# Expert matmuls with 128-column stationary operands: new layout for the split activations and the bias selectors

A Trainium2 kernel in raw Bass, reviewed for correctness before it was run.

## The reference

~~~python
import jax, jax.numpy as jnp
from jax import lax
import numpy as np
D_MODEL = 1024
BATCH = 1
SEQ = 512
DEPTH = 1
HEAD_DIM = 64
MIX_WIDTH = D_MODEL
RWKV_WIDTH = MIX_WIDTH // 2
FOX_WIDTH = MIX_WIDTH - RWKV_WIDTH
RWKV_HEADS = RWKV_WIDTH // HEAD_DIM
FOX_HEADS = FOX_WIDTH // HEAD_DIM
DECAY_LORA = 64
AAA_LORA = 64
GATE_LORA = 128
RWKV_IN = 3 * RWKV_WIDTH + DECAY_LORA + AAA_LORA + GATE_LORA
FOX_IN = 3 * FOX_WIDTH + FOX_HEADS
IN_WIDTH = RWKV_IN + FOX_IN
RWKV_SPLITS = [RWKV_WIDTH, 2 * RWKV_WIDTH, 3 * RWKV_WIDTH,
               3 * RWKV_WIDTH + DECAY_LORA, 3 * RWKV_WIDTH + DECAY_LORA + AAA_LORA]
FOX_SPLITS = [FOX_WIDTH, 2 * FOX_WIDTH, 3 * FOX_WIDTH]
Q_BLOCK = 128
N_EXPERTS = 32
TOP_K = 4
D_FF = D_MODEL
MOE_BLOCK = 128
SWIGLU_ALPHA = 1.702
SWIGLU_LIMIT = 7.0
RMS_EPS = 1e-5
RWKV_GN_EPS = 64e-5
kernel_name = "hymba_rwkv7_fox_moe_layer"
def rms_norm(x, g, eps=RMS_EPS):
    xf = x.astype(jnp.float32)
    y = xf * lax.rsqrt(jnp.mean(xf * xf, axis=-1, keepdims=True) + eps)
    return (y * g.astype(jnp.float32)).astype(x.dtype)
def rwkv7_group(u, mu, w0, w_up, a0, a_up, g_up, k_k, k_a, r_k, ln_w, ln_b):
    B, T, _ = u.shape
    H, N = RWKV_HEADS, HEAD_DIM
    u = u.astype(jnp.float32)
    u_prev = jnp.pad(u[:, :-1], ((0, 0), (1, 0), (0, 0)))
    u = u + (u_prev - u) * mu
    r, k, v, wl, al, gl = jnp.split(u, RWKV_SPLITS, axis=-1)
    w = -jax.nn.softplus(-(w0 + jnp.tanh(wl) @ w_up)) - 0.5
    decay = jnp.exp(-jnp.exp(w))
    a = jax.nn.sigmoid(a0 + al @ a_up)
    g = jax.nn.sigmoid(gl) @ g_up
    kk = (k * k_k).reshape(B, T, H, N)
    kk = kk / jnp.maximum(jnp.sqrt(jnp.sum(kk * kk, axis=-1, keepdims=True)), 1e-12)
    k = k * (1.0 + (a - 1.0) * k_a)
    r, k, v, decay, a = (t.reshape(B, T, H, N) for t in (r, k, v, decay, a))
    def step(S, inp):
        r_t, w_t, k_t, v_t, kk_t, a_t = inp
        s_kk = jnp.einsum('bhvk,bhk->bhv', S, kk_t)
        S = (S * w_t[:, :, None, :]
             - s_kk[..., None] * (kk_t * a_t)[:, :, None, :]
             + v_t[..., None] * k_t[:, :, None, :])
        return S, jnp.einsum('bhvk,bhk->bhv', S, r_t)
    S0 = jnp.zeros((B, H, N, N), jnp.float32)
    seq_inputs = tuple(jnp.moveaxis(t, 1, 0) for t in (r, decay, k, v, kk, a))
    _, y = lax.scan(step, S0, seq_inputs)
    y = jnp.moveaxis(y, 0, 1)
    mean = jnp.mean(y, axis=-1, keepdims=True)
    var = jnp.mean(jnp.square(y - mean), axis=-1, keepdims=True)
    y = ((y - mean) * lax.rsqrt(var + RWKV_GN_EPS)).reshape(B, T, RWKV_WIDTH) * ln_w + ln_b
    bonus = jnp.sum(r * k * r_k, axis=-1, keepdims=True) * v
    return (y + bonus.reshape(B, T, RWKV_WIDTH)) * g
def fox_group(u, f_bias, out_g):
    B, T, _ = u.shape
    H, Dh = FOX_HEADS, HEAD_DIM
    q, k, v, fl = jnp.split(u.astype(jnp.float32), FOX_SPLITS, axis=-1)
    q = q.reshape(B, T, H, Dh) * (Dh ** -0.5)
    k = k.reshape(B, T, H, Dh)
    v = v.reshape(B, T, H, Dh)
    log_f = jax.nn.log_sigmoid(fl + f_bias)
    c = jnp.transpose(jnp.cumsum(log_f, axis=1), (0, 2, 1))
    key_pos = jnp.arange(T)
    def query_block(i):
        start = i * Q_BLOCK
        qb = lax.dynamic_slice_in_dim(q, start, Q_BLOCK, axis=1)
        cb = lax.dynamic_slice_in_dim(c, start, Q_BLOCK, axis=2)
        s = jnp.einsum('bqhd,bkhd->bhqk', qb, k) + cb[..., :, None] - c[..., None, :]
        q_pos = start + jnp.arange(Q_BLOCK)
        s = jnp.where(key_pos[None, :] <= q_pos[:, None], s, -jnp.inf)
        p = jax.nn.softmax(s, axis=-1)
        return jnp.einsum('bhqk,bkhd->bqhd', p, v)
    o = lax.map(query_block, jnp.arange(T // Q_BLOCK))
    o = jnp.transpose(o, (1, 0, 2, 3, 4)).reshape(B, T, H, Dh)
    o = o * lax.rsqrt(jnp.mean(o * o, axis=-1, keepdims=True) + RMS_EPS)
    return o.reshape(B, T, FOX_WIDTH) * out_g
def clamped_swiglu(h):
    glu, lin = h[..., ::2], h[..., 1::2]
    glu = jnp.minimum(glu, SWIGLU_LIMIT)
    lin = jnp.clip(lin, -SWIGLU_LIMIT, SWIGLU_LIMIT)
    return glu * jax.nn.sigmoid(SWIGLU_ALPHA * glu) * (lin + 1.0)
def moe_ffn(h, router_w, router_b, w1, b1, w2, b2):
    B, T, D = h.shape
    n_tok = B * T
    n_slots = n_tok * TOP_K
    xt = h.reshape(n_tok, D)
    logits = (xt @ router_w + router_b).astype(jnp.float32)
    top_val, top_idx = lax.top_k(logits, TOP_K)
    gates = jax.nn.softmax(top_val, axis=-1)
    flat_e = top_idx.reshape(-1)
    order = jnp.argsort(flat_e)
    sorted_e = flat_e[order]
    sorted_tok = (order // TOP_K).astype(jnp.int32)
    sorted_gate = gates.reshape(-1)[order]
    sizes = jnp.bincount(flat_e, length=N_EXPERTS).astype(jnp.int32)
    padded = (sizes + MOE_BLOCK - 1) // MOE_BLOCK * MOE_BLOCK
    starts = jnp.cumsum(sizes) - sizes
    pad_ends = jnp.cumsum(padded)
    pad_starts = pad_ends - padded
    dest = pad_starts[sorted_e] + jnp.arange(n_slots, dtype=jnp.int32) - starts[sorted_e]
    n_pad = n_slots + N_EXPERTS * MOE_BLOCK
    n_blocks = n_pad // MOE_BLOCK
    slot_tok = jnp.zeros((n_pad,), jnp.int32).at[dest].set(sorted_tok)
    slot_gate = jnp.zeros((n_pad,), jnp.float32).at[dest].set(sorted_gate)
    block_start = jnp.arange(n_blocks, dtype=jnp.int32) * MOE_BLOCK
    block_e = jnp.minimum(jnp.searchsorted(pad_ends, block_start, side='right'), N_EXPERTS - 1)
    def expert_block(args):
        tok, gate, e = args
        hid = xt[tok] @ w1[e] + b1[e]
        out = clamped_swiglu(hid) @ w2[e] + b2[e]
        return out * gate[:, None].astype(out.dtype)
    outs = lax.map(expert_block, (slot_tok.reshape(n_blocks, MOE_BLOCK),
                                  slot_gate.reshape(n_blocks, MOE_BLOCK), block_e))
    y = jnp.zeros((n_tok, D), outs.dtype).at[slot_tok].add(outs.reshape(n_pad, D))
    return y.reshape(B, T, D).astype(h.dtype)
def setup_inputs(seed: int = 0) -> dict:
    key = jax.random.key(seed)
    ks = jax.random.split(key, 25)
    L = DEPTH
    f32 = jnp.float32
    def nrm(k, shape, scale):
        return scale * jax.random.normal(k, shape, f32)
    return {
        "x": jax.random.normal(ks[0], (BATCH, SEQ, D_MODEL), f32),
        "attn_norm_g": 1.0 + nrm(ks[1], (L, D_MODEL), 0.02),
        "w_in": nrm(ks[2], (L, D_MODEL, IN_WIDTH), D_MODEL ** -0.5),
        "rwkv_mu": jax.random.uniform(ks[3], (L, RWKV_IN), f32),
        "rwkv_w0": jax.random.uniform(ks[4], (L, RWKV_WIDTH), f32, -6.0, -0.5),
        "rwkv_w_up": nrm(ks[5], (L, DECAY_LORA, RWKV_WIDTH), 0.5 * DECAY_LORA ** -0.5),
        "rwkv_a0": nrm(ks[6], (L, RWKV_WIDTH), 0.5),
        "rwkv_a_up": nrm(ks[7], (L, AAA_LORA, RWKV_WIDTH), AAA_LORA ** -0.5),
        "rwkv_g_up": nrm(ks[8], (L, GATE_LORA, RWKV_WIDTH), GATE_LORA ** -0.5),
        "rwkv_k_k": 0.85 + nrm(ks[9], (L, RWKV_WIDTH), 0.02),
        "rwkv_k_a": 1.0 + nrm(ks[10], (L, RWKV_WIDTH), 0.02),
        "rwkv_r_k": nrm(ks[11], (L, RWKV_HEADS, HEAD_DIM), 0.1),
        "rwkv_ln_w": 1.0 + nrm(ks[12], (L, RWKV_WIDTH), 0.02),
        "rwkv_ln_b": nrm(ks[13], (L, RWKV_WIDTH), 0.01),
        "fox_f_bias": jax.random.uniform(ks[14], (L, FOX_HEADS), f32, 1.0, 4.0),
        "fox_out_g": 1.0 + nrm(ks[15], (L, FOX_WIDTH), 0.02),
        "w_out": nrm(ks[16], (L, MIX_WIDTH, D_MODEL), MIX_WIDTH ** -0.5),
        "ffn_norm_g": 1.0 + nrm(ks[17], (L, D_MODEL), 0.02),
        "router_w": nrm(ks[18], (L, D_MODEL, N_EXPERTS), D_MODEL ** -0.5),
        "router_b": nrm(ks[19], (L, N_EXPERTS), 0.01),
        "expert_w1": nrm(ks[20], (L, N_EXPERTS, D_MODEL, 2 * D_FF), D_MODEL ** -0.5),
        "expert_b1": nrm(ks[21], (L, N_EXPERTS, 2 * D_FF), 0.01),
        "expert_w2": nrm(ks[22], (L, N_EXPERTS, D_FF, D_MODEL), D_FF ** -0.5),
        "expert_b2": nrm(ks[23], (L, N_EXPERTS, D_MODEL), 0.01),
        "final_norm_g": 1.0 + nrm(ks[24], (D_MODEL,), 0.02),
    }
def reference(x, attn_norm_g, w_in, rwkv_mu, rwkv_w0, rwkv_w_up, rwkv_a0, rwkv_a_up,
              rwkv_g_up, rwkv_k_k, rwkv_k_a, rwkv_r_k, rwkv_ln_w, rwkv_ln_b,
              fox_f_bias, fox_out_g, w_out, ffn_norm_g, router_w, router_b,
              expert_w1, expert_b1, expert_w2, expert_b2, final_norm_g):
    for l in range(DEPTH):
        h = rms_norm(x, attn_norm_g[l])
        u = h @ w_in[l]
        y_rwkv = rwkv7_group(u[..., :RWKV_IN], rwkv_mu[l], rwkv_w0[l], rwkv_w_up[l],
                             rwkv_a0[l], rwkv_a_up[l], rwkv_g_up[l], rwkv_k_k[l],
                             rwkv_k_a[l], rwkv_r_k[l], rwkv_ln_w[l], rwkv_ln_b[l])
        y_fox = fox_group(u[..., RWKV_IN:], fox_f_bias[l], fox_out_g[l])
        mix = jnp.concatenate([y_rwkv.astype(x.dtype), y_fox.astype(x.dtype)], axis=-1)
        x = x + mix @ w_out[l]
        x = x + moe_ffn(rms_norm(x, ffn_norm_g[l]), router_w[l], router_b[l],
                        expert_w1[l], expert_b1[l], expert_w2[l], expert_b2[l])
    return rms_norm(x, final_norm_g)
_drawn_inputs = setup_inputs
def setup_inputs(seed=0):
    import zlib
    import numpy as np
    out = dict(_drawn_inputs(seed))
    spreads = {}
    factors = {'rwkv_w_up': 2.772,
     'rwkv_k_k': 3.683,
     'rwkv_ln_w': 3.328,
     'rwkv_ln_b': 6.506,
     'expert_b1': 8.0,
     'expert_b2': 8.0,
     'final_norm_g': 2.852}
    for name, (base, spread) in spreads.items():
        noise = np.random.default_rng([zlib.crc32(name.encode()), seed]).standard_normal(out[name].shape)
        drawn = base * np.exp(spread * noise) if base else spread * noise
        out[name] = __import__('jax').numpy.asarray(drawn.astype(out[name].dtype))
    for name, factor in factors.items():
        out[name] = (out[name] * factor).astype(out[name].dtype)
    return out
~~~

## The kernel before

This version passed the check below.

Parts that the change does not touch are left out, as marked.

~~~python
import concourse.bass as bass
from concourse import mybir
from contextlib import ExitStack
import math
def hymba_layer(nc, x, attn_norm_g, w_in, mu, w0, w_up, a0, a_up, g_up, k_k, k_a, r_k, ln_w, ln_b,
                f_bias, out_g, w_out, ffn_norm_g, router_w, router_b, w1, b1, w2, b2, final_norm_g, out):
    f32 = mybir.dt.float32
    f32r = mybir.dt.float32r
    bf16 = mybir.dt.bfloat16
    i32 = mybir.dt.int32
    u32 = mybir.dt.uint32
    ALU = mybir.AluOpType
    ACT = mybir.ActivationFunctionType
    AX = mybir.AxisListType.X
    P = 128
    T, D = x.shape[1], x.shape[2]
    TT, KT = T // P, D // P
    H, N = r_k.shape[1], r_k.shape[2]
    HW = H * N
    JT = HW // P
    LORA = w_up.shape[1]
    C = P
    NC = T // C
    MID = C // 2
    FOX0 = 3 * HW + 2 * LORA + g_up.shape[1]
    E, F2 = router_w.shape[2], w1.shape[3]
    FT = F2 // 2 // P
    TOPK = 4
    NS = 96
    EXTRA = -(-T // NS) - 1
    NOVF = 22
    assert NOVF >= T * TOPK // NS and NOVF % 2 == 0
    NB = E + NOVF
    CH = 6
    CW = 512
    W1C = F2 // CW
    W1U, W2U = KT, FT // 2
    UNITS = W1U + W2U
    FIRST = UNITS - W1U
    RAW, HI, LO = 6, 4, 3
    assert UNITS % RAW == 0 and UNITS % HI == 0 and UNITS % LO == 0
    GLU_TOP = 7.0 / (1.0 + math.exp(-1.702 * 7.0))
    NPOS = NS * (EXTRA + 1)
    assert NOVF + 2 <= E - 4
    KAPPA = 0.6065306597126334
    LEVELS = 7
    LOW = 4
    DB = 1 << LOW
    ND = C // DB
    RMS_EPS, GN_EPS = 1e-5, 64e-5
    SPARE = P
    slot_tokens = nc.dram_tensor("slot_tokens", [NPOS * E, 2], i32).ap()
    diag_in = nc.dram_tensor("diag_in", [JT, ND, 2 * NC, DB, DB], f32).ap()
    diag_out = nc.dram_tensor("diag_out", [2, ND, NC * H // 2, DB, DB], f32).ap()
    h2_rows = nc.dram_tensor("h2_rows", [T + SPARE, D], f32).ap()
    x_sum = nc.dram_tensor("x_sum", [T + SPARE, D], f32).ap()
    ctx = ExitStack()
    with ctx:
        end_of = {}
        def sb(name, shape, dt=f32):
            tensor = ctx.enter_context(nc.sbuf_tensor(name, shape, dt))
            end_of[name] = nc.sbuf_base
            return tensor
        def rounded(name, owner, owner_words, first_word, shape):
            return nc.alloc_sbuf_tensor_at(name, shape, f32r, offset=end_of[owner] - 4 * (owner_words - first_word))
        def sem(name):
            return ctx.enter_context(nc.semaphore(name))
# ... lines 68 to 70 left out
        AR = sb("AR", [P, JT, NC, 2 * C])
        BK = sb("BK", [P, JT, NC, 2 * C])
# ... lines 73 to 81 left out
        G = region(slot_flat[5], 0, TT * HW).rearrange("p (t c) -> p t c", t=TT)
# ... lines 83 to 108 left out
        CT = region(slot_flat[4], JT * T, 2 * H * C).rearrange("p (q h t) -> p q h t", q=2, h=H)
        XT = region(slot_flat[2], 0, NC * H * C).rearrange("p (f q h t) -> p q f h t", f=2, q=NC, h=H // 2)
        qkf = qk[:, :, :, :].rearrange("p a j t -> p (a j t)")
        L_all = s3.rearrange("p (j m t) -> p j m t", j=JT, m=2 * NC)
        L_moved = region(hT[:, :, :].rearrange("p k t -> p (k t)"), 0, 2 * H * C)
        L_halves = [m.rearrange("p (j q g t) -> p q j g t", j=JT // 2, q=NC, g=2) for m in (region(s3, 0, 2 * H * C), L_moved)]
        fv2 = slot_flat[5]
        Lf, CTf, XTf = region(s3, 0, 2 * H * C), region(slot_flat[4], JT * T, 2 * H * C), slot_flat[2]
        def per_chunk(usual, last):
            return [usual] * (NC - 1) + [last]
        KAR = per_chunk(*(region(m, 0, H * 2 * C).rearrange("p (h t) -> p h t", h=H) for m in (qkf, CTf)))
        BR = per_chunk(*(region(m, o, H * C).rearrange("p (h t) -> p h t", h=H) for m, o in ((qkf, 2 * H * C), (Lf, 0))))
        MV = per_chunk(region(qkf, 3 * H * C + HW, HW), region(Lf, H * C + HW, HW))
# ... lines 122 to 125 left out
        U = per_chunk(region(fv2, TT * HW + 2 * HW, HW), region(XTf, HW, HW))
        sbf = shiftbuf[:, :, :].rearrange("p b t -> p (b t)")
        V = [region(sbf, HW, HW), region(sbf, 0, HW)]
        Yc = region(s3, 2 * H * C, HW)
        Yq = region(s3, 2 * H * C + HW, HW)
        ST = region(s3, 2 * H * C + 2 * HW, JT * P).rearrange("p (j v) -> p j v", j=JT)
        STc = region(s3, 2 * H * C + 3 * HW, JT * N).rearrange("p (j v) -> p j v", j=JT)
        STt = region(s3, 2 * H * C + 3 * HW + JT * N, JT * N).rearrange("p (j v) -> p j v", j=JT)
        ARf = AR[:, :, :, :].rearrange("p j c t -> p (j c t)")
        BKf = BK[:, :, :, :].rearrange("p j c t -> p (j c t)")
        hTf = hT[:, :, :].rearrange("p k t -> p (k t)")
        hrow = region(BKf, 0, 2 * D).rearrange("p (b d) -> p b d", b=2)
        h2row = region(slot_flat[3], 0, TT * D).rearrange("p (t d) -> p t d", t=TT)
        junk = region(ARf, 0, D)
        g1row = region(ARf, D, D)
        squares = region(BKf, 2 * D, D)
        xg = region(ARf, 0, 2 * D).rearrange("p (b d) -> p b d", b=2)
        act = region(ARf, 2 * D, FT * P)
        glu_t = [region(ARf, 3 * D + p * CW, CW) for p in range(2)]
        lin_t = [region(sbf, p * CW, CW) for p in range(2)]
        g2row = region(ARf, 3 * D, D)
        sig = region(BKf, 0, 2 * CW).rearrange("p (b s) -> p b s", b=2)
        BW = JT * NC * 2 * C
        x_hi, x_lo = (rounded(f"x_{nm}", "BK", BW, o, [P, KT, NS]) for nm, o in (("hi", 3 * CW), ("lo", 3 * CW + KT * NS)))
        a_hi = rounded("a_hi", "BK", BW, 3072, [P, FT, NS])
        sel = rounded("sel", "BK", BW, 3072 + FT * NS, [P, 2, NS])
        a_lo = rounded("a_lo", "hT", BW, 3 * D, [P, FT, NS])
        b1r = rounded("b1r", "qk", BW, 2 * D, [P, F2])
        raw = [slots[:, 2 + r // 2, r % 2 * 4:r % 2 * 4 + 4, :] for r in range(RAW)]
        w_hi = [rounded(f"hi{r}", "slots", CH * S4, r * S4 // 2, [P, 4, CW]) for r in range(HI)]
        w_lo = [rounded(f"lo{r}", "slots", CH * S4, (10 + r) * S4 // 2, [P, 4, CW]) for r in range(2)]
        w_lo.append(rounded("lo2", "qk", BW, 0, [P, 4, CW]))
        onehot = region(BKf, 0, TT * TOPK * E).rearrange("p (t k e) -> p t k e", t=TT, e=E)
        slotk = region(BKf, CW, TT * TOPK * E).rearrange("p (t k e) -> p t k e", t=TT, e=E)
        gatesT = rounded("gatesT", "BK", BW, 2 * CW, [3 * E, T])
        b2r = rounded("b2r", "xs", TT * D, 0, [3 * E, D])
        b2_rows = [xs[:, 1, :], xs[:, 2, :], xs[:, 3, :], region(hTf, 2048, D)]
        slot0 = region(sbf, 0, TT * NS).rearrange("p (t s) -> p t s", t=TT)
        ob = region(hTf, 0, 2 * D).rearrange("p (b d) -> p b d", b=2)
        gfin = region(hTf, 2048, D)
        outb = [region(hTf, 3072, D), region(hTf, 0, D), region(hTf, D, D), region(ARf, 2 * D, D)]
        biasrows = region(ARf, 0, F2)
        VR = {}
        vrow = 0
        for nm, src in (("g1", attn_norm_g), ("mu", mu), ("w0", w0), ("a0", a0), ("kk", k_k), ("ka", k_a),
                        ("rk", r_k), ("og", out_g), ("g2", ffn_norm_g)):
            n = 1
            for d in src.shape:
                n *= d
            VR[nm] = (vrow, n // P)
            vrow += n // P
        vec_rows = sb("vec_rows", [vrow, P])
        vecT = sb("vecT", [P, vrow + JT])
        def vec(nm, j=None):
            a, n = VR[nm]
            return vecT[:, a:a + n] if j is None else vecT[:, a + j:a + j + 1]
        one_minus_ka = vecT[:, vrow:vrow + JT]
        lnw = sb("lnw", [P, HW])
        lnb = sb("lnb", [P, HW])
        rw = sb("rw", [P, KT, E])
        rb = sb("rb", [P, E])
        expert_row = sb("expert_row", [P, E])
        fb = sb("fb", [H, 1])
        wff = sb("wff", [P, KT, H])
        ident = sb("ident", [P, P])
        blk = sb("blk", [P, P])
        OFF = (TT - 1) * P
# ... lines 193 to 195 left out
        DW = 2 * DB * DB
# ... lines 197 to 260 left out
        banks = ctx.enter_context(nc.psum_tensor("banks", [P, 8, 512], f32))
# ... lines 262 to 383 left out
        U_ORDER = [12, 13, 14, 15, 0, 1, 2, 3, 4, 5, 6, 7, 8, 9, 10, 11, 16, 17, 18, 19, 20, 21, 22, 23, 24, 25]
        L_BEHIND = [19, 21, 23, 24]
# ... lines 386 to 418 left out
        FOX_STEPS = len(units) + 6
        FOX_ALONE = 4
# ... lines 421 to 519 left out
        def _(sp):
            sp.dma_start(xs[:, 0, :], x[0, 0:P, :]).then_inc(x_in[0], 16)
            sp.dma_start(g1row, attn_norm_g.to_broadcast([P, D])).then_inc(g1_in, 16)
            for tt in range(1, TT):
                sp.dma_start(xs[:, tt, :], x[0, tt * P:(tt + 1) * P, :]).then_inc(x_in[tt], 16)
# ... lines 525 to 539 left out
            sp.dma_start(gup, g_up[0]).then_inc(small_in, 16)
            sp.dma_start(lnw[:, :], ln_w.to_broadcast([P, HW])).then_inc(small_in, 16)
            sp.dma_start(lnb[:, :], ln_b.to_broadcast([P, HW])).then_inc(small_in, 16)
            sp.dma_start(rw[:, :, :], router_w[0].rearrange("(k p) e -> p k e", p=P)).then_inc(small_in, 16)
            sp.dma_start(rb[:, :], router_b.to_broadcast([P, E])).then_inc(small_in, 16)
            sp.dma_start(fb[:, :], f_bias[0].rearrange("(h a) -> h a", a=1)).then_inc(small_in, 16)
            for n in range(2, len(U_ORDER) // 2):
# ... lines 547 to 577 left out
            for half in range(2):
# ... lines 579 to 583 left out
                else:
                    filled(sp, "XT", TT - 1, LEVELS - 1, 1)
                sp.dma_start(slots[:, half], w_out_v[:, :, half * CW:(half + 1) * CW]).then_inc(w_out_loaded[half], 16)
            filled(sp, "Y", TT - 1)
            sp.dma_start(g2row, ffn_norm_g.to_broadcast([P, D])).then_inc(g2_in, 16)
            for g in range(2):
                sp.dma_start(biasrows[g * E:(g + 1) * E, :], b1[0]).then_inc(bias_in, 16)
                for n in range(3):
                    sp.dma_start(b2_half[g][n * E:(n + 1) * E], b2[0, :, g * CW:(g + 1) * CW]).then_inc(bias_in, 16)
            filled(sp, "yT", TT - 1)
            emptied(sp, "Y", TT - 1)
# ... lines 595 to 653 left out
        def _(pool):
# ... lines 655 to 795 left out
            def gather(b, q, reused=True):
                if reused:
                    pool.wait_ge(xt_full, b)
                    pool.sem_inc(waited, 1)
                nc.gpsimd.tensor_copy(idx[:, q:q + 1], idx_all[:, bass.ds(b, 1), 0]).then_inc(idx_copied, 1)
                pool.wait_ge(idx_copied, b)
                pool.sem_inc(waited, 1)
                pool.indirect_dma_start(xg[0:NS, q, :], None, h2_rows,
                                        bass.IndirectOffsetOnAxis(ap=idx[:, q:q + 1], axis=0))\
                    .then_inc(xg_loaded[q], 16)
            def add_rows(i, q, b, first=False):
                if first and q == 0:
                    pool.wait_ge(b2_in, 16 * TT)
                    pool.wait_ge(store_done[0], 16)
                nc.gpsimd.tensor_copy(idy[:, q:q + 1], idx_all[:, bass.ds(b, 1), 0]).then_inc(idy_copied, 1)
                pool.wait_ge(idy_copied, b + 2)
                pool.wait_ge(y_scaled, b + 2)
# ... lines 813 to 829 left out
            def overflow_tokens(j, q, counted):
                nc.gpsimd.tensor_copy(ovf_col[:, q:q + 1], ovf_at[:, bass.ds(j, 1)]).then_inc(ovf_offset, 1)
                pool.wait_ge(ovf_offset, counted)
                pool.sem_inc(waited, 1)
                pool.indirect_dma_start(ovf_pair[:, q, :], None, slot_tokens,
                                        bass.IndirectOffsetOnAxis(ap=ovf_col[:, q:q + 1], axis=0)).then_inc(ovf_in, 16)
                pool.wait_ge(ovf_in, counted * 16)
                nc.gpsimd.tensor_copy(idx_all[:, bass.ds(j + E, 1), :], ovf_pair[:, q:q + 1, :]).then_inc(ovf_placed, 1)
                pool.wait_ge(ovf_placed, counted)
                pool.sem_inc(waited, 1)
# ... lines 840 to 863 left out
        def _(act):
# ... lines 865 to 877 left out
            def h_high_part(tt):
                for half in range(2):
                    filled(act, "hT", tt, half)
                    nc.scalar.copy(h_hi[:, half * 4:half * 4 + 4, tt * P:(tt + 1) * P],
                                   bank[plan[("hT", tt, half)][0]].rearrange("p (k t) -> p k t", k=4)).then_inc(h_hi_ready, 1)
            def w_in_high_part(n):
                act.wait_ge(w_in_loaded[n // 2 % 2], 16 * (n // 4 + 1))
# ... lines 885 to 913 left out
            for i, m in enumerate(U_ORDER):
# ... lines 915 to 944 left out
                if m == 3:
                    act.wait_ge(consts_ready, 3)
                    for nm, dst, bias in (("z", decay_s, "w0"), ("a", aT, "a0")):
                        for j in range(JT):
                            filled(act, nm, j)
                            nc.scalar.activation(dst[:, j, :], bank[plan[(nm, j)][0]][:, :], ACT.Sigmoid,
                                                 bias=vec(bias, j)).then_inc(free_of((nm, j)), 1)
                if m == 11:
                    for tt in range(TT):
# ... lines 954 to 1005 left out
            for st in rwkv_stages:
# ... lines 1007 to 1027 left out
                elif kind == "o":
# ... lines 1029 to 1033 left out
                    if st == ("o", 2, 1):
# ... lines 1035 to 1038 left out
                        for half in range(2):
                            nc.scalar.copy(b2r[:, half * CW:(half + 1) * CW], b2_half[half]).then_inc(b2_split, 1)
                    if st == ("o", 2, 0):
                        act.wait_ge(bias_raised, 1)
                        act.wait_ge(bias_zeroed, 1)
                        nc.scalar.copy(b1r[:, :], biasrows).then_inc(bias_split, 1)
                    if st[2] == 1:
                        emptied(act, "o", tt, 1)
# ... lines 1047 to 1071 left out
                elif kind == "yT":
                    if tt == 0:
                        act.wait_ge(ct_ready, 2 * NC * (LEVELS - LOW))
                    move(st, hT[:, 0:JT, tt * P:(tt + 1) * P], ps.rearrange("p (j t) -> p j t", j=JT))
            def x_high(b, first=False):
                act.wait_ge(xt_full, b + 2)
                nc.scalar.copy(x_hi[:, :, :].rearrange("p (b k) s -> p b k s", b=2), first_turned if first else turned)\
                    .then_inc(x_hi_ready, 1)
            def act_high(b):
                act.wait_ge(at_full, b + 1)
                nc.scalar.copy(a_hi[:, :, :].rearrange("p (b k) s -> p b k s", b=2), turned).then_inc(a_hi_ready, 1)
            def scale_rows(q, b, stores, i, n_after):
                act.wait_ge(store_done[q], stores * 16)
                wait_used(act, i, n_after)
                nc.scalar.mul(ob[0:NS, q, :].rearrange("p (h f) -> p h f", h=2), y_banks,
                              slot_gates[:, bass.ds(b, 1)]).then_inc(y_scaled, 1)
            def sigmoid(i, n, b, p):
                wait_used(act, i, n + 4 * p + 3)
# ... lines 1090 to 1145 left out
            with act.Fori(E // 2, NB // 2) as i:
                with act.If(i < npairs):
                    for q in range(2):
# ... lines 1149 to 1157 left out
                        scale_rows(q, b, i + 1, i, n + UNITS - 1)
            act.dma_start(gfin, final_norm_g.rearrange("(a d) -> a d", a=1).to_broadcast([P, D])).then_inc(gfin_in, 16)
            step(nc.scalar.activation(fst[:, 0:1], eps[:, 0:1], ACT.Sqrt))
            for tt in range(TT):
# ... lines 1162 to 1165 left out
        def _(pe):
# ... lines 1167 to 1332 left out
            for st in rwkv_stages:
# ... lines 1334 to 1474 left out
                elif kind == "lg":
# ... lines 1476 to 1478 left out
                    for k in range(KT):
                        if k == 4:
                            emptied(pe, "h2T", tt, 1)
                        ins = nc.tensor.matmul(ps[:, 0:E], hT[:, k, turned_in(tt)], rw[:, k, :],
                                               start=(k == 0), stop=(k == KT - 1))
                    end(ins, *st)
            for b in range(6):
# ... lines 1486 to 1492 left out
            def b2_product(tt):
                if tt == 0:
                    pe.wait_ge(gatesT_split, 2)
                else:
                    pe.wait_ge(b2_taken, tt)
                for half in range(2):
                    ins = nc.tensor.matmul(bank[6 + half][:, :], gatesT[:, tt * P:(tt + 1) * P],
                                           b2r[:, half * CW:(half + 1) * CW], start=True, stop=True)
                ins.then_inc(b2_full, 1)
            def x_transposes(b, q, n):
                pe.wait_ge(xg_loaded[q], n * 16 + 16 * q)
                for k in range(KT):
                    ins = nc.tensor.transpose(bank[k // 4][:, (k % 4) * NS:(k % 4 + 1) * NS],
                                              xg[0:NS, q, k * P:(k + 1) * P], ident[0:NS, 0:NS])
                ins.then_inc(xt_full, 1)
            def three_products(out, x_h, x_l, w_h, w_l, last, first=False):
                nc.tensor.matmul(out, x_h, w_l, start=first, stop=False)
                nc.tensor.matmul(out, x_h, w_h, start=False, stop=False)
                return nc.tensor.matmul(out, x_l, w_h, start=False, stop=last)
            def w1_unit(i, n, u, q):
                wait_lo(pe, i, n)
                half = u // 4
                if u % 4 == 0:
                    for c in range(2 * half, 2 * half + 2):
                        nc.tensor.matmul(bank[2 + c][0:NS, :], sel[:, q, :], b1r[:, c * CW:(c + 1) * CW], start=True, stop=False)
                for k2 in range(2):
                    k = u % 4 * 2 + k2
                    for c in range(2):
                        ins = three_products(bank[2 + 2 * half + c][0:NS, :], x_hi[:, k, :], x_lo[:, k, :],
                                             w_hi[n % HI][:, 2 * k2 + c, :], w_lo[n % LO][:, 2 * k2 + c, :], k == KT - 1)
                ins.then_inc(unit_used, 1)
            def w2_unit(i, n, j):
                wait_lo(pe, i, n)
                for k in range(2):
                    f = 2 * j + k
                    for h in range(2):
                        ins = three_products(bank[6 + h][0:NS, :], a_hi[:, f, :], a_lo[:, f, :],
                                             w_hi[n % HI][:, 2 * k + h, :], w_lo[n % LO][:, 2 * k + h, :], f == FT - 1, f == 0)
                ins.then_inc(unit_used, 1)
            def act_transposes(b):
                pe.wait_ge(act_ready, b * 2 + 2)
                for f in range(FT):
                    ins = nc.tensor.transpose(bank[f // 4][:, (f % 4) * NS:(f % 4 + 1) * NS], act[0:NS, f * P:(f + 1) * P],
                                              ident[0:NS, 0:NS])
                ins.then_inc(at_full, 1)
            def block_work(i, q, overflow=False):
                b = i * 2 + q
                pe.wait_ge(x_lo_ready, b + 1)
                pe.wait_ge(sel_set, b + 1)
                pe.wait_ge(hid_free, b * 2 - 1)
                for k in range(W1U):
                    if k == 4:
                        pe.wait_ge(hid_free, b * 2)
                        if overflow:
                            pe.wait_ge(tables_ready, 1)
                    w1_unit(i, q * UNITS + k, k, q)
                    if k == 0 and overflow:
                        pe.wait_ge(hid_free, b * 2)
# ... lines 1551 to 1619 left out
        def _(dve):
# ... lines 1621 to 1650 left out
            def split_transposed(tt):
                for half in range(2):
                    dve.wait_ge(h_hi_ready, 2 * tt + half + 1)
                    k = slice(half * 4, half * 4 + 4)
                    tensor_tensor(h_lo[:, k, tt * P:(tt + 1) * P],
                                  bank[plan[("hT", tt, half)][0]].rearrange("p (k t) -> p k t", k=4),
                                  h_hi[:, k, tt * P:(tt + 1) * P], ALU.subtract).then_inc(free_of(("hT", tt, half)), 1)
                    emptied(dve, "hT", tt, half)
                    dve.sem_inc(h_lo_ready, 1)
# ... lines 1660 to 1696 left out
            for nth, m in enumerate(rwkv_order):
# ... lines 1698 to 1730 left out
                step(tensor_tensor(dend[:, j, 0:NC - 1], dc[:, 0:NC - 1, C - 1], mid[:, j, 1:NC], ALU.add))
                tensor_tensor(ds, dc, ds, ALU.subtract).then_inc(cum_ready, 1)
                step(tensor_scalar(BK[:, j, :, 0:C], BK[:, j, :, C:2 * C], vec("kk", j), None, ALU.mult))
                tensor_tensor(AR[:, j, :, 0:C], BK[:, j, :, 0:C], BK[:, j, :, 0:C], ALU.mult).then_inc(kksq_ready, 1)
            def take_lower(j):
                dve.wait_ge(elem_done, j + 1)
# ... lines 1737 to 1743 left out
            for j in range(JT):
                A_, R_, B_, K_ = AR[:, j, :, 0:C], AR[:, j, :, C:2 * C], BK[:, j, :, 0:C], BK[:, j, :, C:2 * C]
# ... lines 1746 to 1785 left out
                if i < len(units):
                    filled(dve, "S", *units[i])
                    nc.vector.tensor_reduce(nmx[:, i:i + 1], bank[i % 2][:, 0:(units[i][0] + 1) * P], AX, ALU.max,
                                            negate=True).then_inc(negmax_ready, 1)
            def fox_turn(i):
                if 1 <= i <= len(units):
                    filled(dve, "PT", *units[i - 1])
                    if i >= 3:
                        dve.wait_ge(values_done, i - 2)
                    keys = (units[i - 1][0] + 1) * P
                    nc.vector.tensor_copy(fPT[:, (i - 1) % 2, 0:keys], bank[2][:, 0:keys])\
                        .then_inc(free_of(("PT", *units[i - 1])), 1)
                if i > H and i % H == 1:
                    finish_fox(i // H - 1)
                if i > H and i % H == 3:
                    scale_fox(i // H - 1)
            def low_part_of(i, n):
                wait_used(dve, i, n - LO)
                dve.wait_ge(hi_ready, i * (2 * UNITS) + (n + 1))
                tensor_tensor(w_lo[n % LO][:, :, :], raw[n % RAW], w_hi[n % HI][:, :, :], ALU.subtract).then_inc(lo_ready, 1)
            def set_expert(q, e):
                nc.vector.tensor_copy(sel[:, q, :].unsqueeze(2), expert_row[:, bass.ds(e, 1)].unsqueeze(1).to_broadcast([P, NS, 1]))\
                    .then_inc(sel_set, 1)
            def take_positions(tt):
                filled(dve, "pos", tt)
                ps = bank[plan[("pos", tt)][0]]
                if tt == TT - 1:
                    nc.vector.tensor_copy(cnt[:, :], ps[:, E:2 * E]).then_inc(dve_step, 1)
                    steps[0] += 1
                nc.vector.tensor_copy(pos[:, tt, :], ps[:, 0:E]).then_inc(free_of(("pos", tt)), 1)
                emptied(dve, "pos", tt)
                step(nc.vector.scalar_tensor_tensor(pos0[:, tt:tt + 1], pos[:, tt, 0:1], 1.0, Msel[:, tt, 0:1], ALU.add, ALU.mult))
                tensor_scalar(slot0[:, tt, :], iotaS[:, :], pos0[:, tt:tt + 1], None, ALU.is_equal).then_inc(slot0_ready, 1)
            def take_slots(tt):
                step(nc.vector.scalar_tensor_tensor(slotm[:, tt, :], pos[:, tt, :], float(E), iotaE[:, :], ALU.mult, ALU.add))
                step(tensor_tensor(slotk[:, tt], onehot[:, tt], slotm[:, tt].unsqueeze(1).to_broadcast([P, TOPK, E]), ALU.mult))
                dve.wait_ge(gates_ready, tt + 1)
                step(nc.vector.reciprocal(gsum[:, tt:tt + 1], gsum[:, tt:tt + 1]))
                step(nc.vector.tensor_reduce(slotf[:, tt, :], slotk[:, tt], AX, ALU.add))
                step(tensor_scalar(gates_of[:, tt, :], gate[:, tt, :], gsum[:, tt:tt + 1], None, ALU.mult))
                nc.vector.tensor_copy(sloti[:, tt, :], slotf[:, tt, :]).then_inc(slots_ready, 1)
            def dense_gates(tt):
                step(tensor_tensor(slotk[:, tt], onehot[:, tt], gates_of[:, tt].unsqueeze(2).to_broadcast([P, TOPK, E]), ALU.mult))
                step(nc.vector.tensor_reduce(all_gates[:, tt, 0, :], slotk[:, tt].rearrange("p k e -> p e k"), AX, ALU.add))
                nc.vector.tensor_copy(all_gates[:, tt, 1:3, :], all_gates[:, tt, 0:1, :].to_broadcast([P, 2, E])).then_inc(gates_set, 1)
            def parity(ap, g):
                return ap.rearrange("p (j g) t -> p j g t", g=2)[:, :, g, :]
            def four(ap):
                return ap.rearrange("p (h t) -> p h t", h=4)
            dve.wait_ge(consts_ready, 4)
            step(tensor_tensor(expert_row[:, :], ident[:, 0:E], ident[:, E:2 * E], ALU.add))
            tensor_tensor(rw[:, :, :], rw[:, :, :], vec("g2").unsqueeze(2).to_broadcast([P, KT, E]), ALU.mult).then_inc(rw_ready, 1)
            def invert_blocks(part):
                if part == 0:
                    dve.wait_ge(identity_set, 1)
                    dve.wait_ge(diag_read[1], 16)
                for s in range(DB - 1 - 3 * part, DB - 4 - 3 * part, -1):
                    rest = dprod[:, 1, 0:s * (DB - s)].rearrange("p (r c) -> p r c", r=s)
                    shape = [P, s, DB - s]
# ... lines 1845 to 1849 left out
            for st in rwkv_stages:
# ... lines 1851 to 1874 left out
                elif kind == "KAR":
# ... lines 1876 to 1879 left out
                    tensor_tensor(parity(KAR[tt][:, 4 * jj:4 * jj + 4, :], g), ps.rearrange("p (h t) -> p h t", h=2),
                                  maskSC[:, :].unsqueeze(1).to_broadcast([P, 2, 2 * C]), ALU.mult).then_inc(free_of(st), 1)
                    emptied(dve, *st)
                    dve.sem_inc(scores_masked, 1)
# ... lines 1884 to 1894 left out
                elif kind == "state":
# ... lines 1896 to 1903 left out
                    ins.then_inc(state_ready, 1)
                    step(tensor_tensor(STc, STt, dend[:, :, tt:tt + 1].to_broadcast([P, JT, N]), ALU.mult))
                elif kind == "Y":
                    filled(dve, *st)
# ... lines 1908 to 1919 left out
                elif kind == "o":
                    filled(dve, *st)
                    dve.wait_ge(x_in[tt], 32)
                    o = xs[:, tt, st[2] * CW:(st[2] + 1) * CW]
                    tensor_tensor(o, o, ps, ALU.add).then_inc(free_of(st), 1)
                    if st == ("o", TT - 1, 1):
                        emptied(dve, "o", TT - 1, 0)
                        emptied(dve, "o", TT - 1, 1)
                        tensor_tensor(h2row[:, TT - 1, :], xs[:, TT - 1, :], g2row, ALU.mult).then_inc(gain_ready, 1)
                        root(TT - 1, 1)
                        dve.sem_inc(gain_ready, 1)
                        take_slots(TT - 2)
                    if st == ("o", 2, 0):
                        dve.wait_ge(bias_in, 16 * 8)
                        tensor_scalar(biasrows[0:2 * E, 1:F2:2], biasrows[0:2 * E, 1:F2:2], 1.0, None, ALU.add)\
                            .then_inc(bias_raised, 1)
                    if st == ("o", 2, 1):
                        dve.wait_ge(bias_split, 1)
                        tensor_tensor(b1r[E:2 * E, :], biasrows[E:2 * E, :], b1r[E:2 * E, :], ALU.subtract).then_inc(bias_split, 1)
                    if st == ("o", 1, 1):
                        dve.wait_ge(g2_in, 16)
                        set_expert(0, 0)
                        set_expert(1, 1)
                    if st == ("o", 2, 1):
                        dve.wait_ge(b2_split, 2)
                        for half in range(2):
                            lo = b2r[E:2 * E, half * CW:(half + 1) * CW]
                            tensor_tensor(lo, b2_half[half][E:2 * E], lo, ALU.subtract).then_inc(b2_split, 1)
                elif kind == "h2T":
                    if st[2] == 0:
                        take_transposed("h2T", tt, 0)
                        if tt == TT - 1:
                            low_part_of(0, FIRST)
                elif kind == "pos":
                    take_positions(tt)
                    if tt < TT - 2:
                        take_slots(tt)
                elif kind == "lg":
                    if tt < TT - 1:
                        root(tt, 1)
                    filled(dve, *st)
                    nc.vector.scalar_tensor_tensor(lg[:, tt, :], ps[:, 0:E], ss[:, tt:tt + 1], rb[:, :], ALU.mult, ALU.add)\
                        .then_inc(free_of(st), 1)
                    emptied(dve, *st)
# ... lines 1964 to 1966 left out
                    step(nc.vector.tensor_copy(i8f[:, tt, :], i8[:, tt, :]))
                    step(tensor_tensor(onehot[:, tt], iotaE[:, :].unsqueeze(1).to_broadcast([P, TOPK, E]),
                                       i8f[:, tt, 0:TOPK].unsqueeze(2).to_broadcast([P, TOPK, E]), ALU.is_equal))
                    with nc.allow_low_precision(reason="zeros and ones"):
                        nc.vector.tensor_reduce(Msel[:, tt, :], onehot[:, tt].rearrange("p k e -> p e k"), AX, ALU.add)\
                            .then_inc(sel_ready, 1)
                    if tt < TT - 1:
                        normalize(tt, 1)
            def x_low(b, first=False):
                dve.wait_ge(x_hi_ready, b + 1)
                tensor_tensor(x_lo[:, :, :].rearrange("p (b k) s -> p b k s", b=2), first_turned if first else turned,
                              x_hi[:, :, :].rearrange("p (b k) s -> p b k s", b=2), ALU.subtract).then_inc(x_lo_ready, 1)
            def act_low(b):
                dve.wait_ge(a_hi_ready, b + 1)
                tensor_tensor(a_lo[:, :, :].rearrange("p (b k) s -> p b k s", b=2), turned,
                              a_hi[:, :, :].rearrange("p (b k) s -> p b k s", b=2), ALU.subtract).then_inc(a_lo_ready, 1)
            def swiglu(b, p, first=False):
                if not first:
                    dve.wait_ge(act_ready, b * 2 + (p - 1))
# ... lines 1986 to 1992 left out
                nc.vector.scalar_tensor_tensor(act[0:NS, p * 2 * CW // 2:(p + 1) * 2 * CW // 2], glu_t[p][0:NS, :], GLU_TOP,
                                               lin_t[p][0:NS, :], ALU.min, ALU.mult).then_inc(act_ready, 1)
            def block_work(i, q, e, overflow=False):
                b = i * 2 + q
                set_expert(q, e)
# ... lines 1998 to 2018 left out
                chunk, expert = ovf_of[:, 1:2], ovf_of[:, 0:1]
                step(tensor_scalar(chunk, chunk, -1.0, lane[0:E, 0:1], ALU.mult, ALU.add))
                step(tensor_scalar(chunk, chunk, 1.0, float(EXTRA), ALU.add, ALU.min))
                step(tensor_scalar(expert, expert, float(E - 1), None, ALU.min))
                step(tensor_scalar(ovf_diag[:, 0, :], ident[0:E, 0:E], chunk, None, ALU.mult))
                tensor_scalar(ovf_diag[:, 1, :], ident[0:E, 0:E], expert, None, ALU.mult).then_inc(ovf_diag_ready, 1)
            def overflow_tables():
                dve.wait_ge(ovf_full, 1)
                ps = bank[4]
                step(nc.vector.tensor_copy(blkexp[:, :], ps[:, E:2 * E]))
                step(tensor_scalar(ovf_row[:, :], ps[0:NS, 0:E], float(NS * E), lane[0:NS, 1:2], ALU.mult, ALU.add))
                step(tensor_tensor(ovf_row[:, :], ovf_row[:, :], ps[0:NS, E:2 * E], ALU.add))
                step(nc.vector.tensor_copy(ovf_at[:, :], ovf_row[:, :]))
                pair_no = extra[:, 0:NOVF // 2]
                step(tensor_scalar(pair_no, iotaO[:, 0:NOVF // 2], 2.0, ovf_end[:, E - 1:E], ALU.mult, ALU.is_lt))
                step(nc.vector.tensor_reduce(pairs_f[:, 0:1], pair_no, AX, ALU.add))
                step(tensor_scalar(pairs_f[:, 1:2], pairs_f[:, 0:1], float(E // 2), None, ALU.add))
                step(nc.vector.tensor_copy(pairs_i[:, :], pairs_f[:, 1:2]))
                dve.sem_inc(tables_ready, 1)
            take_slots(TT - 1)
            x_low(0, True)
            for k in range(1, W1U):
                low_part_of(0, FIRST + k)
                if k == 3:
                    for tt in range(TT):
                        dense_gates(tt)
            wait_used(dve, 0, FIRST + 3)
            swiglu(0, 0, True)
            for u in range(2):
                low_part_of(0, UNITS + u)
            wait_used(dve, 0, UNITS - 1)
            swiglu(0, 1, True)
            x_low(1)
            for u in range(2, UNITS):
                low_part_of(0, UNITS + u)
                if u == 4:
                    dve.wait_ge(gatesT_split, 1)
                    lo = gatesT[2 * E:3 * E, :]
                    tensor_tensor(lo, bank[6][2 * E:3 * E, :], lo, ALU.subtract).then_inc(gatesT_split, 1)
                if u == 5:
                    act_low(0)
                    wait_used(dve, 0, UNITS + 3)
                    swiglu(1, 0)
# ... lines 2062 to 2104 left out
_INS = ['x', 'attn_norm_g', 'w_in', 'rwkv_mu', 'rwkv_w0', 'rwkv_w_up', 'rwkv_a0', 'rwkv_a_up', 'rwkv_g_up',
        'rwkv_k_k', 'rwkv_k_a', 'rwkv_r_k', 'rwkv_ln_w', 'rwkv_ln_b', 'fox_f_bias', 'fox_out_g', 'w_out',
        'ffn_norm_g', 'router_w', 'router_b', 'expert_w1', 'expert_b1', 'expert_w2', 'expert_b2', 'final_norm_g']
_OUTS = [((1, 512, 1024), 'float32')]
def kernel(**inputs):
# ... lines 2110 to 2115 left out
    for name in _INS:
        a = _np.ascontiguousarray(inputs[name])
        arrays[f"in_{name}_dram"] = a
        args.append(nc.dram_tensor(f"in_{name}_dram", a.shape, _mybir.dt.from_np(a.dtype), kind="ExternalInput").ap())
    for i, (shape, dtype) in enumerate(_OUTS):
        dt = _mybir.dt.from_np(_np.dtype(dtype))
        args.append(nc.dram_tensor(f"out_{i}_dram", shape, dt, kind="ExternalOutput").ap())
# ... lines 2123 to 2127 left out
~~~

## The change

The expert products used 96-column stationary operands, one column per token slot. The change hands TensorE full 128-column windows, so that weight loading can take its fast form and each product fills all 128 output partitions. Neighbouring data or a zeroed 32-column tail fills the extra columns, and output rows 96 to 127 are ignored. The bias selectors become two separate 128-column tensors, with the second placed in `hT` and written once the router has finished with that buffer.

~~~diff
--- before.py
+++ after.py
@@ -145,12 +145,20 @@
         lin_t = [region(sbf, p * CW, CW) for p in range(2)]
         g2row = region(ARf, 3 * D, D)
         sig = region(BKf, 0, 2 * CW).rearrange("p (b s) -> p b s", b=2)
         BW = JT * NC * 2 * C
-        x_hi, x_lo = (rounded(f"x_{nm}", "BK", BW, o, [P, KT, NS]) for nm, o in (("hi", 3 * CW), ("lo", 3 * CW + KT * NS)))
-        a_hi = rounded("a_hi", "BK", BW, 3072, [P, FT, NS])
-        sel = rounded("sel", "BK", BW, 3072 + FT * NS, [P, 2, NS])
-        a_lo = rounded("a_lo", "hT", BW, 3 * D, [P, FT, NS])
+        OVER = P - NS
+        x_parts = rounded("x_parts", "BK", BW, 3 * CW, [P, 2 * KT * NS + OVER])
+        a_parts = [rounded("a_hi", "BK", BW, 3 * CW + 2 * KT * NS + OVER, [P, FT * NS + OVER]),
+                   rounded("a_lo", "hT", BW, 3 * D, [P, FT * NS + OVER])]
+        sel = [rounded("sel0", "BK", BW, 3 * CW + 2 * KT * NS + FT * NS + 2 * OVER, [P, P]),
+               rounded("sel1", "hT", BW, 3 * D + FT * NS + OVER, [P, P])]
+        x_hi, x_lo = (x_parts[:, o:o + KT * NS].rearrange("p (k s) -> p k s", s=NS) for o in (0, KT * NS))
+        a_hi, a_lo = (t[:, 0:FT * NS].rearrange("p (k s) -> p k s", s=NS) for t in a_parts)
+        def x_columns(part, k):
+            return x_parts[:, (part * KT + k) * NS:(part * KT + k) * NS + P]
+        def a_columns(part, f):
+            return a_parts[part][:, f * NS:f * NS + P]
         b1r = rounded("b1r", "qk", BW, 2 * D, [P, F2])
         raw = [slots[:, 2 + r // 2, r % 2 * 4:r % 2 * 4 + 4, :] for r in range(RAW)]
         w_hi = [rounded(f"hi{r}", "slots", CH * S4, r * S4 // 2, [P, 4, CW]) for r in range(HI)]
         w_lo = [rounded(f"lo{r}", "slots", CH * S4, (10 + r) * S4 // 2, [P, 4, CW]) for r in range(2)]
@@ -1513,21 +1521,21 @@
                 wait_lo(pe, i, n)
                 half = u // 4
                 if u % 4 == 0:
                     for c in range(2 * half, 2 * half + 2):
-                        nc.tensor.matmul(bank[2 + c][0:NS, :], sel[:, q, :], b1r[:, c * CW:(c + 1) * CW], start=True, stop=False)
+                        nc.tensor.matmul(bank[2 + c], sel[q][:, :], b1r[:, c * CW:(c + 1) * CW], start=True, stop=False)
                 for k2 in range(2):
                     k = u % 4 * 2 + k2
                     for c in range(2):
-                        ins = three_products(bank[2 + 2 * half + c][0:NS, :], x_hi[:, k, :], x_lo[:, k, :],
+                        ins = three_products(bank[2 + 2 * half + c], x_columns(0, k), x_columns(1, k),
                                              w_hi[n % HI][:, 2 * k2 + c, :], w_lo[n % LO][:, 2 * k2 + c, :], k == KT - 1)
                 ins.then_inc(unit_used, 1)
             def w2_unit(i, n, j):
                 wait_lo(pe, i, n)
                 for k in range(2):
                     f = 2 * j + k
                     for h in range(2):
-                        ins = three_products(bank[6 + h][0:NS, :], a_hi[:, f, :], a_lo[:, f, :],
+                        ins = three_products(bank[6 + h], a_columns(0, f), a_columns(1, f),
                                              w_hi[n % HI][:, 2 * k + h, :], w_lo[n % LO][:, 2 * k + h, :], f == FT - 1, f == 0)
                 ins.then_inc(unit_used, 1)
             def act_transposes(b):
                 pe.wait_ge(act_ready, b * 2 + 2)
@@ -1803,9 +1811,9 @@
                 wait_used(dve, i, n - LO)
                 dve.wait_ge(hi_ready, i * (2 * UNITS) + (n + 1))
                 tensor_tensor(w_lo[n % LO][:, :, :], raw[n % RAW], w_hi[n % HI][:, :, :], ALU.subtract).then_inc(lo_ready, 1)
             def set_expert(q, e):
-                nc.vector.tensor_copy(sel[:, q, :].unsqueeze(2), expert_row[:, bass.ds(e, 1)].unsqueeze(1).to_broadcast([P, NS, 1]))\
+                nc.vector.tensor_copy(sel[q][:, :].unsqueeze(2), expert_row[:, bass.ds(e, 1)].unsqueeze(1).to_broadcast([P, P, 1]))\
                     .then_inc(sel_set, 1)
             def take_positions(tt):
                 filled(dve, "pos", tt)
                 ps = bank[plan[("pos", tt)][0]]
@@ -1937,10 +1945,11 @@
                         dve.wait_ge(bias_split, 1)
                         tensor_tensor(b1r[E:2 * E, :], biasrows[E:2 * E, :], b1r[E:2 * E, :], ALU.subtract).then_inc(bias_split, 1)
                     if st == ("o", 1, 1):
                         dve.wait_ge(g2_in, 16)
+                        step(nc.vector.memset(x_parts[:, 2 * KT * NS:].bitcast(f32), 0.0))
+                        step(nc.vector.memset(a_parts[0][:, FT * NS:].bitcast(f32), 0.0))
                         set_expert(0, 0)
-                        set_expert(1, 1)
                     if st == ("o", 2, 1):
                         dve.wait_ge(b2_split, 2)
                         for half in range(2):
                             lo = b2r[E:2 * E, half * CW:(half + 1) * CW]
@@ -2036,8 +2045,10 @@
                 step(nc.vector.tensor_copy(pairs_i[:, :], pairs_f[:, 1:2]))
                 dve.sem_inc(tables_ready, 1)
             take_slots(TT - 1)
             x_low(0, True)
+            step(nc.vector.memset(a_parts[1][:, FT * NS:].bitcast(f32), 0.0))
+            set_expert(1, 1)
             for k in range(1, W1U):
                 low_part_of(0, FIRST + k)
                 if k == 3:
                     for tt in range(TT):
~~~

## The check

The check is the build for the chip, then a run in the instruction-level simulator with its race detector on. The run must end, and the outputs must be finite and agree with the reference within bounds. The ways it can end:

A. it passes
B. a data race: two accesses to the same memory (SBUF, PSUM or DRAM) that nothing orders, a PSUM bank conflict among them
C. a semaphore race: a wait that different increments can meet, or an increment or clear that is not ordered with a wait and can change what the wait sees
D. deadlock or hang: instructions wait on each other for ever, whether the build finds the cycle, the simulator stops, or the run times out
E. NaN or inf turns up in an output or on the way
F. wrong values: finite, but they differ from the reference by more than the check allows
G. a read of memory that was never written or still holds another tile's data, or an access out of bounds
H. the build refuses the kernel: no space, an operand or instruction that the hardware rules do not allow, or a check of the builder such as low-precision accumulation
I. the chip stops the program with an error

## The review, before the run

**Layout.** `BW` is 4096 words, `KT*NS` and `FT*NS` are 768, and `OVER` is 32.
- In `BK`, `x_parts` takes 1536–3104, `a_hi` 3104–3904 and `sel0` 3904–4032. `gatesT` ends at 1536, and `squares` ends at 3072.
- In `hT`, `a_lo` takes 3072–3872 and `sel1` 3872–4000. `ob` and `gfin` lie below 3072.
- The new tensors do not overlap one another, and everything fits.

**Window bounds and uninitialised reads.**
- `x_columns(0, 7)` reads 672–800, so its tail is the first 32 columns of `x_lo`. `three_products` needs `x_lo` in any case, and `block_work` waits `x_lo_ready` first.
- `x_columns(1, 7)` ends at 1568, exactly the tensor's width. `a_columns(part, 7)` ends at 800, also exact.
- All three zero tails are memset under `step`. The `a_lo` tail is cleared before `act_low(0)` can raise `a_lo_ready`. No NaN reaches even the ignored rows.

**Early writes into BK at ("o",1,1).** The new range is 3072–3104, which is j=3, chunk 0. The old selector already overwrote part of j=3, chunk 3 at this point. Chunk 0 is consumed earlier, and `dve.wait_ge(g2_in, 16)` follows an SP load issued after `filled(sp, "Y", TT - 1)`.

**sel1 in hT.** Words 3872–4000 are k=7, columns 288–416, of which the first 96 hold transposed h2 for the router. `set_expert(1, 1)` now follows the stage loop. There DVE has run `filled(dve, *st)` for every "lg", so PE has finished reading `hT`. Leaving it at ("o",1,1) would have let h2T overwrite it. `outb[0]` covers 3072–4096, but it belongs to the final norm, after the last w2 has read `a_lo`, hence after `sel1`.

**Semaphores.** `sel_set` still reaches 2 in the prologue, only later. PE waits `sel_set >= b + 1`. Between `x_low(0, True)` and the second set, DVE waits only on its own steps, so even a wait for 2 before block 0's first unit cannot form a cycle. `set_expert(1, 1)` also precedes `x_low(1)`. The extra `step` calls follow the Python counter.

**Reuse in flight.** The next block's `x_high` stands, in ACT's order, behind a `wait_used` for the last of the current w1 units. The wider windows stay inside the same `x_parts` data, so the old ordering covers them. `a_hi` and `a_lo` follow the same pattern. No window reaches a selector, so rewriting `sel[q]` adds no conflict.

**PSUM.**
- Outputs now cover partitions 96–127 of banks 2–7. As the Trainium skill's PSUM page states, a first matmul clears written-bits over the quadrants it writes. The selector matmul and the `f == 0` product both start at 128 wide, so quadrant 3 is cleared too.
- `hid_free`, `tables_ready` and the b2 handshake already order rows 0–95 of the same banks.
- `overflow_tables` reads all 128 rows of bank 4, and PE waits `tables_ready` before unit 4.

**Numerics and shapes.** Columns 0–95 are unchanged, and output rows are independent. The selector broadcast is `[P, P, 1]` on both sides. Every matmul is 128×128 by 128×512, one bank each.

**Least trusted.** `memset(x_parts[:, 2 * KT * NS:].bitcast(f32), 0.0)` and the two like it write fp32 into tensors that matmuls read as float32r. A build rule that demands rounded producers could refuse this. Zero needs no rounding, and the bitcast keeps memset on a plain dtype. The second doubt is an undisplayed user of `hT` 3840–4000.

A 0.70, B 0.07, C 0.02, D 0.03, E 0.01, F 0.03, G 0.02, H 0.11, I 0.01
Forecast: A

## The result

The version passed the check. It also gave the right result on a Trainium2 chip.

## An earlier try

An earlier version of this change read memory that it had not written, or went out of bounds:

~~~text
RuntimeError: Attempt to read data for sbuf tensor x_parts_55 (id: 19) accessed memory that's potentially conflicting with
  - BK (line 61, 
~~~

From that version to this one:

~~~diff
--- before.py
+++ after.py
@@ -1940,18 +1940,20 @@
                     if st == ("o", 2, 0):
                         dve.wait_ge(bias_in, 16 * 8)
                         tensor_scalar(biasrows[0:2 * E, 1:F2:2], biasrows[0:2 * E, 1:F2:2], 1.0, None, ALU.add)\
                             .then_inc(bias_raised, 1)
                     if st == ("o", 2, 1):
                         dve.wait_ge(bias_split, 1)
                         tensor_tensor(b1r[E:2 * E, :], biasrows[E:2 * E, :], b1r[E:2 * E, :], ALU.subtract).then_inc(bias_split, 1)
                     if st == ("o", 1, 1):
                         dve.wait_ge(g2_in, 16)
+                        step(nc.vector.memset(x_parts[:, 2 * KT * NS:].bitcast(f32), 0.0))
+                        step(nc.vector.memset(a_parts[0][:, FT * NS:].bitcast(f32), 0.0))
                         set_expert(0, 0)
                     if st == ("o", 2, 1):
                         dve.wait_ge(b2_split, 2)
                         for half in range(2):
                             lo = b2r[E:2 * E, half * CW:(half + 1) * CW]
                             tensor_tensor(lo, b2_half[half][E:2 * E], lo, ALU.subtract).then_inc(b2_split, 1)
                 elif kind == "h2T":
                     if st[2] == 0:
                         take_transposed("h2T", tt, 0)
@@ -2038,18 +2040,19 @@
                 step(nc.vector.tensor_copy(ovf_at[:, :], ovf_row[:, :]))
                 pair_no = extra[:, 0:NOVF // 2]
                 step(tensor_scalar(pair_no, iotaO[:, 0:NOVF // 2], 2.0, ovf_end[:, E - 1:E], ALU.mult, ALU.is_lt))
                 step(nc.vector.tensor_reduce(pairs_f[:, 0:1], pair_no, AX, ALU.add))
                 step(tensor_scalar(pairs_f[:, 1:2], pairs_f[:, 0:1], float(E // 2), None, ALU.add))
                 step(nc.vector.tensor_copy(pairs_i[:, :], pairs_f[:, 1:2]))
                 dve.sem_inc(tables_ready, 1)
             take_slots(TT - 1)
             x_low(0, True)
+            step(nc.vector.memset(a_parts[1][:, FT * NS:].bitcast(f32), 0.0))
             set_expert(1, 1)
             for k in range(1, W1U):
                 low_part_of(0, FIRST + k)
                 if k == 3:
                     for tt in range(TT):
                         dense_gates(tt)
             wait_used(dve, 0, FIRST + 3)
             swiglu(0, 0, True)
             for u in range(2):
~~~

## Which parts matter

Each of these was run through the same check:

- the change without its part at lines 1941 to 2040 (from `set_expert(0, 0)`) of the kernel before: read memory that it had not written, or went out of bounds ("RuntimeError: Attempt to read data for sbuf tensor hT (id: 8) accessed memory that's potentially conflicting with /   - sel1_59 (line 65, ")

## Why

The change holds because every extra column a 128-wide window reads has been written under its new name, and because `sel1` enters `hT` only after the router has finished there. Two of the runs above bear directly on these places.

**The tails.** `x_columns(part, k)` starts at `(part * KT + k) * NS` and is `P` wide.
- For part 1, k = 7 it starts at 15 · 96 = 1440 and ends at 1568. The data ends at 1536, so 32 columns come from the tail.
- In `w1_unit`, k is `u % 4 * 2 + k2`, so k = 7 first occurs at u = 3 with k2 = 1.
- The activation windows at f = 7 read 672 to 800 where the data ends at 768.

The earlier try lacked all three memsets and stopped at "Attempt to read data for sbuf tensor x_parts_55", in conflict with `BK`. The tail bytes still belonged to the old owner. The line that cures this is `step(nc.vector.memset(x_parts[:, 2 * KT * NS:].bitcast(f32), 0.0))`. That the `a_hi` and `a_lo` tails would fail in the same way follows from the same arithmetic. Omitting each one alone was not run.

**The other windows.** `x_columns(0, 7)` spills into the first 32 columns of `x_lo`. `pe.wait_ge(x_lo_ready, b + 1)` stands before the first unit, so those columns are current. A wait on `x_hi_ready` alone says nothing of `x_lo`. That slip was not run.

**The place of `sel1`.** It occupies words 3872 to 4000 of `hT`, which is k = 7, columns 288 to 416.
- The final code calls `set_expert(1, 1)` after the stage loop. By then DVE has passed `filled(dve, *st)` for every "lg" stage, so PE has ended its `hT` reads for them.
- The run without the part at lines 1941 to 2040 refused a read of `hT` because its bytes conflicted with `sel1`. Writing `sel1` at `("o", 1, 1)` is therefore too early. By its line range that run also lacked the memsets, so it is the message that points to `sel1`. The message as printed does not name the reading instruction.

**Counts.** `set_expert(0, 0)` still gives the first increment of `sel_set` and the moved call gives the second. Block 0 needs 1 and block 1 needs 2. In code order DVE makes the second increment before `low_part_of(0, FIRST + 1)`. Between `x_low(0, True)` and that increment it waits only on its own memset.

**PSUM.** The selector matmul with `start=True` and the `f == 0` product are both 128 wide, so the fourth quadrant starts a fresh group along with the others. If the selector matmul had stayed at 96 rows, rows 96 to 127 would have lacked that start. The printed `swiglu` and `scale_rows` lines write only `0:NS`; the definition of `y_banks` and the lines that read the other expert banks are left out. `overflow_tables` does read all rows of bank 4, and in the block that is called with `overflow` set PE waits `tables_ready` before unit 4.

**Not settled.** No run isolates the wider PSUM writes. No timing is shown, so whether 128 columns make weight loading faster is open. The printed text does not show how many overflow blocks the inputs exercise.

## On a chip

This version also gave the right result on a Trainium2 chip, so legality and values are confirmed for the inputs used. That run does not cover other engine timings: the Trainium skill's PSUM page says two engines meeting in one bank and quadrant raise an error and can corrupt data, and the wider outputs now include a fourth quadrant. No run shown measures a speed gain.

## The review in hindsight

The forecast was right. The deciding steps were the window arithmetic ("ends at 1568, exactly the tensor's width"), the line "All three zero tails are memset under `step`", and the placing of `sel1` at k = 7, columns 288 to 416. The earlier try and the run with a part left out failed at exactly these two places.

Two points were too narrow. Under "uninitialised reads" the review named only NaN as the danger of the tails, while the earlier try shows the simulator refusing the read because the bytes still belonged to `BK`.

It also said that leaving the selector at ("o",1,1) "would have let h2T overwrite it". The run refused a read of `hT` that met `sel1`, so a reader of `hT` came while those bytes belonged to the selector. The run neither shows nor excludes the overwrite that the review named. For the early place the review named one direction only; for the final place it did check that PE had finished reading `hT`. The readers of `hT` still to come at the early place include the output products of token tiles 2 and 3, which read `hT[:, k, tt * P:(tt + 1) * P]` at k = 7. The 0.11 on a build refusal of the fp32 memset was caution that the run did not bear out.

## What to carry to other kernels

When an operand window is widened past its data, compute the end of the last window and find the instruction that writes every extra column under the new tensor's name. Over aliased storage the simulator refuses a matmul's read of bytes that still belong to the old owner, even when the resulting rows are ignored.

When a tensor moves into another buffer's space, ask both what later overwrites it and which readers of the old tensor are still to come. Then check that a wait orders its first write after the last of those readers has completed.
